# A change to a kernel

A Trainium2 kernel in raw Bass. Each change is traced through the code before it is run; then its result is given, and at the end why.

## The inputs

From the reference program:

~~~python
D_MODEL = 1024
BATCH = 1
SEQ = 512
DEPTH = 1
CHUNK = 64
RWKV_HEADS = 16
RWKV_HEAD_DIM = 64
RWKV_DIM = RWKV_HEADS * RWKV_HEAD_DIM
DECAY_LORA = 64
ICL_LORA = 64
GATE_LORA = 128
RWKV_COLS = 3 * RWKV_DIM + DECAY_LORA + ICL_LORA + GATE_LORA
RWKV_SPLITS = (RWKV_DIM, 2 * RWKV_DIM, 3 * RWKV_DIM, 3 * RWKV_DIM + DECAY_LORA, 3 * RWKV_DIM + DECAY_LORA + ICL_LORA)
GN_EPS = 64e-5
ATT_HQ = 16
ATT_HKV = 4
ATT_GROUP = ATT_HQ // ATT_HKV
ATT_DH = 64
WINDOW = 128
WINDOW_CHUNKS = WINDOW // CHUNK
Q_COLS = ATT_HQ * ATT_DH
KV_COLS = ATT_HKV * ATT_DH
QKV_COLS = Q_COLS + 2 * KV_COLS
N_BRANCH = 2
GATE_COLS = N_BRANCH * D_MODEL
IN_COLS = RWKV_COLS + QKV_COLS + GATE_COLS
D_FF = 2816
CONV_WIDTH = 3
RMS_EPS = 1e-6
NEG_INF = -1e30
kernel_name = 'hybrid_rwkv7_swa_sink_convffn'
_drawn_inputs = setup_inputs
def setup_inputs(seed: int = 0) -> dict:
    key = jax.random.key(seed)
    ks = jax.random.split(key, 32)
    f32 = jnp.float32
    L = DEPTH
    def nrm(k, shape, scale):
        return jax.random.normal(k, shape, f32) * scale
    return {
        'x': nrm(ks[0], (BATCH, SEQ, D_MODEL), 1.0),
        'norm1_g': 1.0 + nrm(ks[1], (L, D_MODEL), 0.05),
        'w_in': nrm(ks[2], (L, D_MODEL, IN_COLS), D_MODEL ** -0.5),
        'rwkv_mu': jax.random.uniform(ks[3], (L, RWKV_COLS), f32),
        'w0': jax.random.uniform(ks[4], (L, RWKV_DIM), f32, -6.0, 0.0),
        'w2': nrm(ks[5], (L, DECAY_LORA, RWKV_DIM), 0.1),
        'a0': nrm(ks[6], (L, RWKV_DIM), 0.5),
        'a2': nrm(ks[7], (L, ICL_LORA, RWKV_DIM), ICL_LORA ** -0.5),
        'g2': nrm(ks[8], (L, GATE_LORA, RWKV_DIM), GATE_LORA ** -0.5),
        'k_k': 0.85 + nrm(ks[9], (L, RWKV_DIM), 0.05),
        'k_a': 1.0 + nrm(ks[10], (L, RWKV_DIM), 0.05),
        'r_k': nrm(ks[11], (L, RWKV_HEADS, RWKV_HEAD_DIM), 0.1),
        'lnx_w': 1.0 + nrm(ks[12], (L, RWKV_DIM), 0.05),
        'lnx_b': nrm(ks[13], (L, RWKV_DIM), 0.02),
        'b_qkv': nrm(ks[14], (L, QKV_COLS), 0.02),
        'attn_sink': nrm(ks[15], (L, ATT_HQ), 1.0),
        'gate_b': nrm(ks[16], (L, GATE_COLS), 0.1),
        'w_proj_a': nrm(ks[17], (L, RWKV_DIM, D_MODEL), RWKV_DIM ** -0.5),
        'w_proj_b': nrm(ks[18], (L, Q_COLS, D_MODEL), Q_COLS ** -0.5),
        'w_out': nrm(ks[19], (L, D_MODEL, D_MODEL), D_MODEL ** -0.5),
        'norm2_g': 1.0 + nrm(ks[20], (L, D_MODEL), 0.05),
        'w_up': nrm(ks[21], (L, D_MODEL, 2 * D_FF), D_MODEL ** -0.5),
        'conv_w': nrm(ks[22], (L, CONV_WIDTH, 2 * D_FF), CONV_WIDTH ** -0.5),
        'conv_b': nrm(ks[23], (L, 2 * D_FF), 0.02),
        'w_down': nrm(ks[24], (L, D_FF, D_MODEL), D_FF ** -0.5),
        'normf_g': 1.0 + nrm(ks[25], (D_MODEL,), 0.05),
    }
def setup_inputs(seed=0):
    import zlib
    import numpy as np
    out = dict(_drawn_inputs(seed))
    spreads = {}
    factors = {'w2': 4.484,
     'k_k': 4.216,
     'k_a': 3.26,
     'lnx_w': 3.757,
     'lnx_b': 8.0,
     'b_qkv': 4.393,
     'attn_sink': 8.0,
     'gate_b': 4.425,
     'conv_b': 4.033}
    for name, (base, spread) in spreads.items():
        noise = np.random.default_rng([zlib.crc32(name.encode()), seed]).standard_normal(out[name].shape)
        drawn = base * np.exp(spread * noise) if base else spread * noise
        out[name] = __import__('jax').numpy.asarray(drawn.astype(out[name].dtype))
    for name, factor in factors.items():
        out[name] = (out[name] * factor).astype(out[name].dtype)
    return out
~~~

## The kernel

This version passes the check below. Parts that the changes do not touch are left out, as marked.

~~~python
from contextlib import ExitStack, contextmanager
import numpy as np
import concourse.bass as bass
from concourse import mybir
F32 = mybir.dt.float32
F32R = mybir.dt.float32r
F16 = mybir.dt.float16
U32 = mybir.dt.uint32
ALU = mybir.AluOpType
ACT = mybir.ActivationFunctionType
AX = mybir.AxisListType.X
P = 128
# ... lines 13 to 15 left out
NT = T // P
C = 128
HD = 64
# ... lines 19 to 22 left out
QKV = 1536
AC = 64
LEVELS = 7
CHUNK_TILE = (1, 3, 5, 7, 9, 11, 13, 15)
# ... lines 27 to 33 stand in the diff
KEY0 = 2 * PAIRS * 2 - 2
RAW, HL = 4, 2
N_AUX, N_QKV, N_RKV, N_GATE, N_PROJ, N_OUT, N_UP = 0, 2, 14, 38, 54, 70, 78
N_FILL = N_RKV + RKV_TILES
FILL_V = N_GATE - N_FILL
N_DOWN = N_UP + 2 * FT
FH = FT // 2
NARROW, WIDE = N_FILL - 3, N_PROJ + 2
EARLY_SUMS = 7
TURN_BANK = (0, 2, 4, 6, 3, 5, 7, 2)
LAST_COLS = (slice(512, 768), slice(768, 1024))
# ... lines 45 to 53 left out
def slot(n):
    return n % 2 if NARROW <= n < WIDE else n % RAW
# ... lines 56 to 72 left out
def build(nc, x, norm1_g, w_in, rwkv_mu, w0, w2, a0, a2, g2, k_k, k_a, r_k, lnx_w, lnx_b,
          b_qkv, attn_sink, gate_b, w_proj_a, w_proj_b, w_out, norm2_g, w_up, conv_w,
          conv_b, w_down, normf_g, out):
    with ExitStack() as ctx:
        def sb(name, shape, dt=F32):
            return ctx.enter_context(nc.sbuf_tensor(name, shape, dt))
# ... lines 79 to 91 left out
        causal = sb("causal", [P, 2 * C])
# ... lines 93 to 106 left out
        carrier = sb("carrier", [P, 8])
        spare = sb("spare", [P, 1])
        K = 1024
        def up_to(name, before, size, multiple, past=0):
# ... lines 111 to 115 left out
        weight_bytes = (RAW + 2 * HL) * KT * P * 4
# ... lines 117 to 120 left out
        raw = sb("raw", [P, RAW, KT, P])
        whi = sb("whi", [P, HL, KT, P], F32R)
        wlo = sb("wlo", [P, HL, KT, P], F32R)
        def over(t, name, shape, past=0):
            return nc.alloc_sbuf_tensor_at(name, shape, F32R, offset=nc.lookup_mloc(t).addr + past)
        lwh = over(raw, "lwh", [P, D], 2 * KT * P * 4)
        gwh = over(raw, "gwh", [P, D], 3 * KT * P * 4)
# ... lines 128 to 132 left out
        def size(shape, dt):
            return (int(np.prod(shape[1:])) * (2 if dt == F16 else 4) + 31) // 32 * 32
        def at(off, name, shape, dt=F32):
            assert off + size(shape, dt) <= arena_bytes, name
            return nc.alloc_sbuf_tensor_at(name, shape, dt, offset=base + off)
        def taker(off, end):
            place = [off]
            def take(name, shape, dt=F32):
                t = at(place[0], name, shape, dt)
                place[0] += size(shape, dt)
                assert place[0] <= end, name
                return t
            return take
        XHL, ZR, QR, KVR = 0, 32 * K, 80 * K, 96 * K
        WR = KVR + 2 * 2 * (T + AC) * 4
# ... lines 148 to 152 left out
        kb = at(KVR, "kb", [P, 2, AC + T])
        vb = at(KVR + 2 * (T + AC) * 4, "vb", [P, 2, AC + T])
        xt = at(ZR, "xt", [P, NT, D])
        junk = at(QR, "junk", [P, D])
        rows = at(QR + 4 * K, "rows", [P, 3, P])
        take = taker(WR, arena_bytes)
        qc = take("qc", [P, KT, AC])
        vc = take("vc", [P, 2, P])
        vtok = take("vtok", [P, 2, 2, HD])
# ... lines 162 to 170 left out
        take = taker(PREP, arena_bytes)
# ... lines 172 to 175 left out
        ar = take("ar", [P, 2, NT, 2 * C])
        bp = take("bp", [P, T])
        kp = take("kp", [P, T])
        shared = PREP + 20 * K + 32
        assert shared >= PREP + 4 * (3 * T + NT * (C + 1) + 4 * NT * C + 2 * T)
        take = taker(shared, arena_bytes)
# ... lines 182 to 185 left out
        take = taker(shared, shared + 10 * K)
# ... lines 187 to 189 left out
        take = taker(QR, KVR)
# ... lines 191 to 195 left out
        zp = take("zp", [P, P])
        yrow = take("yrow", [P, P])
        stm = take("stm", [P, 2, P])
        rkones = take("rkones", [P, P])
# ... lines 200 to 210 stand in the diff
        ybh = at(ZR + 16 * K, "ybh", [P, KT, T], F32R)
        ybl = at(ZR + 32 * K, "ybl", [P, KT, T], F32R)
        mh = at(ZR, "mh", [P, KT, T], F32R)
        ml = at(QR, "ml", [P, KT, T], F32R)
        gl = at(PREP, "gl", [P, 2, 2, T])
        gs = at(PREP + 12 * K + 32, "gs", [P, 2, 2, T])
        ta = at(KVR + 8 * K, "ta", [P, 2, T])
        who = at(KVR + 12 * K, "who", [P, 2, KT, P], F32R)
        wlo2 = at(KVR, "wlo2", [P, 2, KT, P], F32R)
# ... lines 220 to 234 left out
        junk3 = [[at(o, f"junk3_{j}{b}", [P, T]) for b, o in enumerate(pair)]
                 for j, pair in enumerate(((X1 + 16 * K, X1 + 24 * K), (X1 + 18 * K, HS + 8 * K)))]
# ... lines 237 to 251 left out
        ps = [ctx.enter_context(nc.psum_tensor(f"ps{b}", [P, T], F32)) for b in range(8)]
        loaded = [sem(f"loaded{b}") for b in range(RAW)]
        w_hi = sem("w_hi")
        w_half = sem("w_half")
        w_lo = sem("w_lo")
# ... lines 257 to 279 left out
        cleared = sem("cleared")
# ... lines 281 to 315 left out
        g_ps = sem("g_ps")
        g_ready = sem("g_ready")
# ... lines 318 to 398 left out
        def flat(ap):
            return ap.rearrange("p a b -> p (a b)")
# ... lines 401 to 404 left out
        def load_values(n, b, late=False):
# ... lines 406 to 414 left out
        def _(sp):
            def load(n, b, pieces, reuse=3):
                if reuse:
                    sp.wait_ge(w_lo, n - reuse)
# ... lines 419 to 514 left out
        def _(pool):
# ... lines 516 to 540 left out
            for b in range(2):
                for u in range(4):
                    g, ii = divmod(u, 2)
                    src = sv[b][g][ii:ii + 1].to_broadcast([HD, 2])
                    pool.dma_start(sink[b * HD:(b + 1) * HD, 2 * u:2 * u + 2], src,
# ... lines 546 to 550 left out
            for t, value in ((headones, 1.0), (headmean, 1.0 / HD)):
                chain(pool.memset(t[:, :], 0.0))
                for h in range(2):
                    chain(pool.memset(t[h * HD:(h + 1) * HD, h * HD:(h + 1) * HD], value))
            for t, first, value in ((meancols, 0, 1.0 / HD), (keycols, 2 * PAIRS * 2 - 2, 1.0)):
                chain(pool.memset(t[:, :], 0.0))
                for h in range(2):
                    chain(pool.memset(t[h * HD:(h + 1) * HD, first + h:first + h + 1], value))
            chain(pool.memset(causal[:, :], 1.0))
            for o, op in ((0, ALU.is_gt), (C, ALU.is_ge)):
                chain(pool.affine_select(out=causal[:, o:o + C], in_=causal[:, o:o + C],
# ... lines 562 to 586 left out
            pool.dma_start(lora[0:HD, :], w2[0]).then_inc(misc_in, 16)
            pool.dma_start(lora[HD:P, :], a2[0]).then_inc(misc_in, 16)
            pool.dma_start(g2s[:, :], g2[0]).then_inc(misc_in, 16)
            def attention_out(c):
                pool.wait_ge(o_done, c + 1)
                cols = slice(c * AC, (c + 1) * AC)
# ... lines 593 to 596 left out
            def remainder(n):
                pool.wait_ge(n1_ready, n + 1)
                pool.tensor_tensor(n2[:, :, :, :], gb[:, :, :, 0:C], n1[:, :, :, :], ALU.subtract)\
# ... lines 600 to 617 left out
            def weight_sums(k):
                rows, diff = wrow, wdiff
                pool.wait_ge(wrow_in, 32 * (k + 1))
                chain(pool.tensor_tensor(diff[:, :], rows[:, 0, 1, :], rows[:, 0, 0, :],
                                         ALU.subtract))
                pool.dma_start(wsum[k][:, 0], diff[:, :]).then_inc(wsum_stored, 16)
                chain(pool.tensor_tensor(rows[:, 0, 1, :], rows[:, 1, 1, :], rows[:, 0, 1, :],
                                         ALU.subtract))
                pool.dma_start(wsum[k][:, 1], rows[:, 0, 1, :]).then_inc(wsum_stored, 16)
                chain(pool.tensor_tensor(rows[:, 1, 1, :], rows[:, 0, 1, :], rows[:, 0, 0, :],
                                         ALU.add))
                chain(pool.tensor_tensor(rows[:, 1, 0, :], rows[:, 1, 0, :], rows[:, 1, 1, :],
                                         ALU.subtract))
                pool.dma_start(wsum[k][:, 2:4], rows[:, 1]).then_inc(wsum_stored, 16)
# ... lines 632 to 641 left out
            chain(pool.memset(gb[:, :, :, :], 0.0))
            own = gb[:, :, :, 0:C].rearrange("p j h t -> p (j h) t")
            pool.affine_select(out=own, in_=own, compare_op=ALU.not_equal, fill=-1.0, base=0,
                               pattern=[[0, 2 * NT], [-1, C]], channel_multiplier=1)\
                .then_inc(cleared, 1)
            def by_head(rows, c):
                return rows.rearrange("(j c) t -> c j t", j=NT)[c:c + 1].to_broadcast([HD, NT, P])
            def key_norms_in(n):
                for h in range(2):
                    pool.dma_start(kqn[h * HD:(h + 1) * HD, :].rearrange("p (j t) -> p j t", j=NT),
                                   by_head(key_rows, 2 * n + h)).then_inc(kqn_in, 16)
            def bonus_back(d):
                pool.wait_ge(std_ready, d + 1)
                pool.dma_start(bonus_rows, brow[:, :]).then_inc(brow_stored, 16)
                pool.wait_ge(brow_stored, 16 * (d + 1))
                for h in range(2):
# ... lines 658 to 663 stand in the diff
            pool.wait_ge(wsum_stored, 48 * EARLY_SUMS)
            key_norms_in(0)
            attention_out(6)
            attention_out(7)
            pool.wait_ge(ops_ready, 1)
            pool.memset(gk[:, :, :, :], 0.0).then_inc(cleared, 1)
            bonus_product(0)
            pool.wait_ge(q_stored, 16 * 8)
            pool.memset(zp[:, :], 0.0).then_inc(cleared, 1)
            key_norms_in(1)
            remainder(0)
            for n in range(1, PAIRS):
# ... lines 676 to 681 stand in the diff
                remainder(n)
                bonus_back(n - 1)
                if n < PAIRS - 1:
                    pool.wait_ge(rstd_ps, n)
# ... lines 686 to 713 left out
            pool.dma_start(gf[:, :], normf_g.rearrange("(o n) -> o n", o=1).to_broadcast([P, D]))\
# ... lines 715 to 717 left out
        def _(act):
            chain = Chain(act, act_chain)
            def split(n, b, hb, first=False, late=False):
                act.wait_ge(loaded[b], load_values(n, b, late))
                if not first:
                    act.wait_ge(slot_done, n - 1)
                act.activation(flat(whi[:, hb]), flat(raw[:, b]), ACT.Copy).then_inc(w_hi, 1)
            def split_down(t):
                n, dst, kn = N_DOWN + t, (whi, whx)[t % 4 // 2], KT // 2 if t == 3 * FH else KT
                act.wait_ge(loaded[n % RAW], load_values(n, n % RAW))
                act.wait_ge(slot_done, N_DOWN if t < 4 else n - 3)
                act.activation(flat(dst[:, t % 2, 0:kn]), flat(raw[:, n % RAW, 0:kn]), ACT.Copy)\
                    .then_inc(w_hi, 1)
# ... lines 731 to 740 left out
            for name, src in (("g1", norm1_g[0]), ("gn2", norm2_g[0]), ("mu", rwkv_mu[0]),
                              ("w0", w0[0]), ("a0", a0[0]), ("kk", k_k[0]), ("bg", gate_b[0])):
                o, n = PARAMS[name]
                act.dma_start(rows[o:o + n, 0, :], src.rearrange("(n p) -> n p", p=P))\
# ... lines 745 to 778 left out
            act.activation(lora_in[0:HD, :], mixed[0:HD, 0, :], ACT.Tanh)
            act.activation(lora_in[HD:P, :], mixed[HD:P, 0, :], ACT.Copy)
# ... lines 781 to 792 left out
            def window(c):
                act.activation(qc[:, :, :], q[:, :, bass.ds(c * AC, AC)], ACT.Copy,
                               scale=HD ** -0.5).then_inc(win_in, 1)
# ... lines 796 to 828 left out
            def exponentials_of(n):
# ... lines 830 to 833 left out
                act.activation(em[:, :].unsqueeze(2), cum[:, :, C // 2 - 1:C // 2], ACT.Exp)
# ... lines 835 to 848 left out
            def fill_out(t):
                n, bank = N_FILL + t, FILL_BANK[t % 3]
# ... lines 851 to 857 left out
            def weights(n):
                split(n, slot(n), n % HL)
            def token_copies(n):
                if n == 0:
                    act.wait_ge(cleared, 3)
                act.wait_ge(tok_ps, n * 3 + 2)
                act.activation(flat(btok), ps[3][:, :], ACT.Copy).then_inc(tok_ready, 1)
# ... lines 865 to 871 stand in the diff
                               ACT.Copy).then_inc(yh_ready, 1)
            def group(t, g):
                return t[:, 2 * g:2 * g + 2].rearrange("p j h t -> p (j h t)")
            def factor_high(dst, src):
                act.activation(dst[:, :], src[:, :], ACT.Copy).then_inc(factor_hi, 1)
            def invert(n, d, following):
# ... lines 878 to 883 left out
                for lv in range(LEVELS):
# ... lines 885 to 887 left out
                    if lv == 1 and d is None:
                        factor_high(lih, lora_in)
                        keep(z[:, 7, :], N_FILL - 1, 6, 7)
# ... lines 891 to 897 left out
                    if lv == 3:
                        fill_out(3 * n)
                        weights(N_FILL + 3 * n + 2)
# ... lines 901 to 912 left out
            def rkv(t):
                n = N_RKV + t
                if t < RKV_LOOP - 1:
                    weights(n + 2)
                keep(z[:, rkv_tile(t), :], n, t % 2, rkv_tile(t))
                if t == RKV_LOOP - 1:
                    weights(n + 2)
# ... lines 920 to 932 left out
            for t in range(RKV_LOOP):
                if t in CHUNK_TILE:
# ... lines 935 to 937 left out
                    for g in range(2):
                        act.activation(flat(pt[:, 4 * g:4 * g + 4, :]), ps[5 + g][:, :], ACT.Copy)\
                            .then_inc(pt_ready, 1)
                    if c == 6:
                        act.wait_ge(w_lo, NARROW)
# ... lines 943 to 963 left out
            weights(N_FILL + 1)
            token_copies(0)
            invert(0, None, True)
            for n in range(1, PAIRS):
                following = n < PAIRS - 1
                weights(N_FILL + 3 * n)
# ... lines 970 to 977 left out
                weights(N_FILL + 3 * n + 1)
                token_copies(n)
                invert(n, n - 1, following)
            weights(N_PROJ + 1)
# ... lines 982 to 986 left out
            act.activation(flat(ybh[:, 6:8]), flat(q67), ACT.Copy).then_inc(yh_ready, 1)
# ... lines 988 to 991 left out
            act.activation(flat(gs[:, 0]), flat(gl[:, 0]), ACT.Sigmoid).then_inc(gate_ready, 1)
# ... lines 993 to 1011 left out
            def split_out(n, dst, done):
# ... lines 1013 to 1016 left out
                act.activation(flat(dst[:, n % 2]), flat(raw[:, b]), ACT.Copy).then_inc(w_hi, 1)
# ... lines 1018 to 1122 left out
        def _(dve):
            chain = Chain(dve, dve_chain)
            def split(n, b, hb, lo=wlo, hi=whi):
                dve.wait_ge(w_hi, n + 1)
                dve.tensor_tensor(flat(lo[:, hb]), flat(raw[:, b]), flat(hi[:, hb]).bitcast(F32),
                                  ALU.subtract).then_inc(w_lo, 1)
            def lo_part(dst, src, hi, s, k):
                dve.tensor_tensor(dst, src, hi.bitcast(F32), ALU.subtract).then_inc(s, k)
# ... lines 1131 to 1139 left out
            for k in range(KT):
                dve.wait_ge(xh_ready, k + 1)
                dve.scalar_tensor_tensor(xl[:, k, :], ps[k][:, :], col["g1"][:, k:k + 1],
                                         xh[:, k, :].bitcast(F32), ALU.mult, ALU.subtract)\
# ... lines 1144 to 1163 left out
            def maxima(c):
                mask = notfirst[:, bass.ds(c * AC, P)].unsqueeze(1).to_broadcast([P, 4, P])
                dve.wait_ge(scores_ps, 2 * c + 2)
                for half in range(2):
                    last = dve.tensor_tensor(sc[:, half:8:2, :],
                                             ps[2 + half][:, :].rearrange("p (u k) -> p u k", k=P),
                                             mask, ALU.add)
# ... lines 1171 to 1174 left out
                dve.tensor_tensor(es[:, :], sink[:, :], mx[:, :], ALU.subtract)\
                    .then_inc(sc_ready, 1)
            def normalise(c):
# ... lines 1178 to 1180 left out
                dve.tensor_tensor(sc[:, :, :], sc[:, :, :],
                                  den[:, :].unsqueeze(2).to_broadcast([P, 8, P]), ALU.mult)\
# ... lines 1183 to 1190 left out
            def decays(n):
# ... lines 1192 to 1195 left out
                dve.tensor_tensor(chunks(t0[:, :]), chunks(wcum[:, :]),
                                  chunks(wcum[:, :])[:, :, C // 2 - 1:C // 2].to_broadcast(
                                      [P, NT, C]), ALU.subtract).then_inc(rel_ready, 1)
            def prepare(n):
# ... lines 1200 to 1208 left out
                def factor():
                    chain(dve.tensor_scalar(t2[:, :], t1[:, :], 1.0, pcol("ka", n), ALU.subtract,
# ... lines 1211 to 1216 left out
                def a_tilde():
                    dve.wait_ge(exps_ready, n + 1)
                    dve.scalar_tensor_tensor(ar[:, 1 - par2, :, 0:C], chunks(kkn[:, :]), -1.0,
                                             e[:, :, 0:C], ALU.mult, ALU.mult)
                    dve.tensor_tensor(carry[:, par2, 1:NT].unsqueeze(2), e[:, 0:NT - 1, C:C + 1],
                                      em[:, 1:NT].unsqueeze(2), ALU.mult)
                def r_tilde():
                    dve.tensor_tensor(ar[:, 1 - par2, :, C:2 * C], chunks(r_p), e[:, :, 1:C + 1],
                                      ALU.mult)
                def b_hat():
                    dve.tensor_tensor(bp[:, :], t1[:, :], ei[:, :], ALU.mult)
                def k_hat():
                    dve.tensor_tensor(kp[:, :], kmod[:, :], ei[:, :], ALU.mult)\
                        .then_inc(ops_ready, 1)
                return [key, rates, factor, modified, removed, a_tilde, r_tilde, b_hat, k_hat]
            def value_tokens(n):
                if n == 0:
                    dve.wait_ge(cleared, 3)
                dve.wait_ge(tok_ps, n * 3 + 1)
                chain(dve.tensor_reduce(vsum[:, :], ps[2][:, :].rearrange("p (u v) -> p u v", v=HD), AX,
                                        ALU.add))
                dve.scalar_tensor_tensor(vp[:, :, :].rearrange("p j (h v) -> p (j h) v", v=HD),
                                         vsum[:, :].unsqueeze(2).to_broadcast([P, 2 * NT, HD]),
                                         -1.0 / HD,
                                         ps[2][:, :].rearrange("p (u v) -> p u v", v=HD), ALU.mult,
                                         ALU.add).then_inc(vp_ready, 1)
            def spread(dst, src):
                return dve.tensor_copy(dst[:, :].rearrange("p (u v) -> p u v", v=HD),
                                       src[:, :].unsqueeze(2).to_broadcast([P, 2 * NT, HD]))
# ... lines 1246 to 1248 left out
                dve.wait_ge(norm_ready, 1)
                chain(dve.tensor_scalar(krow[:, :], krow[:, :], 1e-12, None, ALU.max))
                dve.reciprocal(krow[:, :], krow[:, :]).then_inc(krow_ready, 1)
            def deviations(d):
# ... lines 1253 to 1269 stand in the diff
            def scaled_output(d):
                dve.wait_ge(rstd_ps, d + 1)
                dve.wait_ge(y_scaled, d + 1)
                chain(dve.tensor_tensor(ysb[:, :], ysb[:, :], ps[6][:, :], ALU.mult))
# ... lines 1274 to 1281 left out
            def weights(n):
                split(n, slot(n), n % HL)
# ... lines 1284 to 1286 left out
            def weights_half(n, half):
                ks = slice(half * KT // 2, (half + 1) * KT // 2)
                if half == 0:
                    dve.wait_ge(w_hi, n + 1)
                last = dve.tensor_tensor(flat(wlo[:, n % HL, ks]), flat(raw[:, slot(n), ks]),
                                         flat(whi[:, n % HL, ks]).bitcast(F32), ALU.subtract)
                last.then_inc((w_half, w_lo)[half], 1)
            def fill_low(t):
                if t < FILL_V:
                    shift(z[:, RKV_TILES + t, :], N_FILL + t, FILL_BANK[t % 3], RKV_TILES + t)
            def invert(n, d, following):
                dve.wait_ge(rk_product, n + 1)
                dve.wait_ge(n1_ready, n + 1)
                dve.tensor_tensor(xx[:, :, :, :].rearrange("p j h t -> p (j h) t"),
                                  n1[:, :, :, :].rearrange("p j h t -> p (j h) t"),
                                  first_level[:, :].unsqueeze(1).to_broadcast([P, 2 * NT, C]),
                                  ALU.mult).then_inc(x_start, 1)
                for lv in range(LEVELS):
                    for g in range(2):
                        dve.wait_ge(v_ps, n * (2 * LEVELS) + (2 * lv + g + 1))
                        vg = v1[:, 2 * g:2 * g + 2].rearrange("p j h t -> p (j h t)")
                        if lv == 0:
                            yg = yy[:, 2 * g:2 * g + 2].rearrange("p j h t -> p (j h) t")
                            mask = level_mask[:, 0, :].unsqueeze(1).to_broadcast([P, 4, C])
                            dve.tensor_tensor(yg, ps[2 * g][:, :].rearrange("p (u t) -> p u t", t=C),
                                              mask, ALU.mult).then_inc(y_start, 1)
                            continue
                        n_b, m = C >> (lv + 1), 1 << lv
                        mask = low_half(level_mask[:, lv, :], lv).unsqueeze(1)\
                            .to_broadcast([P, 4, n_b, m])
                        by_unit = [low_half(t, lv).rearrange("p (u x) c -> p u x c", u=4)
                                   for t in (vg, ps[2 * g][:, :])]
                        dve.tensor_tensor(by_unit[0], by_unit[1], mask, ALU.mult)\
# ... lines 1320 to 1322 left out
                    if lv in (4, 5):
                        weights_half(N_FILL + 3 * n + 2, lv - 4)
                    if lv:
                        for g in range(2):
                            yg = low_half(yy[:, 2 * g:2 * g + 2].rearrange("p j h t -> p (j h t)"),
                                          lv)
                            dve.wait_ge(y_ps, n * (2 * LEVELS - 2) + (2 * lv - 1 + g))
# ... lines 1330 to 1335 stand in the diff
                            scaled_output(d)
                        else:
                            shift(z[:, 7, :], N_FILL - 1, 6, 7)
                    if lv == 4:
# ... lines 1340 to 1359 left out
            def scan(d, pieces):
# ... lines 1361 to 1364 left out
                for j in range(NT):
# ... lines 1366 to 1372 left out
                    if j < NT - 1:
                        dve.wait_ge(s_ps, d * (NT - 1) + j + 1)
                        dve.scalar_tensor_tensor(
                            by_head(stm[:, (j + 1) % 2, :]),
                            ps[4 + j % 2][:, 0:HD].unsqueeze(1).to_broadcast([P, 2, HD]),
# ... lines 1378 to 1380 left out
            def y_lo(t, i, order):
                dst, src, hi = ((yal, z, yah), (ybl, qb, ybh))[t]
                dve.wait_ge(yh_ready, order + 1)
                lo_part(flat(dst[:, 2 * i:2 * i + 2]), flat(src[:, 2 * i:2 * i + 2]),
                        flat(hi[:, 2 * i:2 * i + 2]), yl_ready, 1)
            def rkv(t):
                n = N_RKV + t
                weights(n + 2)
# ... lines 1389 to 1423 left out
            for piece in prep[:6]:
                piece()
            shift(z[:, rkv_tile(t), :], n, t % 2, rkv_tile(t))
            for piece in prep[6:]:
# ... lines 1428 to 1435 stand in the diff
                key, rates, factor, modified, removed, a_tilde, r_tilde, b_hat, k_hat = prepare(n)
# ... lines 1437 to 1449 stand in the diff
                dve.wait_ge(gmul_ps, d + 1)
                dve.scalar_tensor_tensor(bp[:, :], bp[:, :], pcol("lb", d), ps[3][:, :],
                                         ALU.add, ALU.mult)
            def last_output(d):
# ... lines 1454 to 1457 left out
                dve.tensor_tensor(tile(d), ysb[:, :], bp[:, :], ALU.add).then_inc(pair_done, 1)
# ... lines 1459 to 1461 left out
            scan(PAIRS - 1, {("first",): [lambda: weights(N_PROJ + 1)],
# ... lines 1463 to 1467 left out
                             (2, "u"): [lambda: y_lo_of(flat(ybl[:, 6:8]), flat(q67),
                                                        flat(ybh[:, 6:8]), 6)],
# ... lines 1470 to 1476 left out
            weights(N_PROJ + 2)
            y_lo_of(yal[:, 7, :], z[:, 7, :], yah[:, 7, :], 8)
            def projections(i, first=False):
                for u in range(4):
# ... lines 1481 to 1489 left out
                    else:
# ... lines 1491 to 1496 left out
                        lo_part(ml[:, bass.ds(m, 1), :], ta[:, u // 2, :].unsqueeze(1),
# ... lines 1498 to 1501 left out
            def with_x(j, half):
# ... lines 1503 to 1508 left out
                cols = slice(half * T, (half + 1) * T)
                dve.tensor_tensor(x1[:, j, cols], ps[2 * j + half][:, :], x1[:, j, cols],
                                  ALU.add).then_inc(ps_free, 1)
            def normed_low(m):
                dve.wait_ge(xnh_ready, m + 1)
                dve.scalar_tensor_tensor(xnl[:, m, :], ps[TURN_BANK[m]][:, :],
                                         col["gn2"][:, m:m + 1], xnh[:, m, :].bitcast(F32),
                                         ALU.mult, ALU.subtract).then_inc(xnl_ready, 1)
# ... lines 1517 to 1534 left out
            dve.tensor_copy(rs1[:, :].rearrange("p (j c) -> p j c", c=P),
                            stat[:, 4:8].unsqueeze(2).to_broadcast([P, NT, P]))\
# ... lines 1537 to 1540 left out
            def split_a(k):
                dve.wait_ge(hs_hi, k + 1)
                dve.tensor_tensor(har[:, k], ha[:, k], hsh[:, k % 2].bitcast(F32), ALU.subtract)\
                    .then_inc(hs_lo, 1)
            def split_b(k):
                dve.wait_ge(hb_hi, k + 1)
                dve.tensor_tensor(hbr[:, k], hb[:, k], har[:, k, 0:3].bitcast(F32), ALU.subtract)\
                    .then_inc(hb_lo, 1)
            def split_down(t):
                n, kn = N_DOWN + t, KT // 2 if t == 3 * FH else KT
                hi, lo = ((whi, wlo), (whx, wlx))[t % 4 // 2]
                dve.wait_ge(w_hi, n + 1)
                dve.tensor_tensor(flat(lo[:, t % 2, 0:kn]), flat(raw[:, n % RAW, 0:kn]),
                                  flat(hi[:, t % 2, 0:kn]).bitcast(F32), ALU.subtract)\
                    .then_inc(w_lo, 1)
            def sums(i, second):
# ... lines 1557 to 1559 left out
                if not second:
                    dve.wait_ge(h_ready, i * 2 + 2)
                    chain(dve.tensor_tensor(a[1], a[3], b[1], ALU.add))
                    chain(dve.tensor_tensor(a[3], a[0], a[3], ALU.subtract))
                else:
                    chain(dve.tensor_tensor(a[2], a[1], a[0], ALU.subtract))
                    dve.tensor_tensor(b[2], b[0], a[2], ALU.subtract).then_inc(hsum_ready, 1)
# ... lines 1567 to 1711 left out
        def _(pe):
            class Tile:
# ... lines 1714 to 1716 left out
                def __call__(self, count):
                    n, hb, o = self.n, self.n % HL, ps[self.bank][:, :]
                    for _ in range(count):
# ... lines 1720 to 1722 left out
                        if k == (KT // 2 if self.half else 0):
                            pe.wait_ge(w_lo, n + 1)
# ... lines 1725 to 1733 left out
            class Split:
# ... lines 1735 to 1737 left out
                def high(self, count):
                    o, hi = ps[self.bank][:, :], self.src[0]
                    for _ in range(count):
                        k, part = divmod(self.m, 2)
                        if self.m == 0:
                            pe.wait_ge(w_lo, self.n + 1)
# ... lines 1744 to 1754 left out
            def product(n, hb, bank, hi, lo, kn=KT, first=True, last=True, tile_n=None, ready=None):
                pe.wait_ge(w_lo, n + 1)
# ... lines 1757 to 1769 left out
            pe.transpose(ps[7][:, 0:KT], rows[0:KT, 0, :], ident[0:KT, 0:KT]).then_inc(par_t, 1)
# ... lines 1771 to 1789 left out
            for i, n in enumerate(PAR_ROWS):
                ins = pe.transpose(ps[7][:, o:o + n], rows[0:n, i, :], ident[0:n, 0:n])
                o += n
            ins.then_inc(par_t, 1)
            pe.wait_ge(w_hi, 2)
            for k in range(KT):
                for part in (xh, xl):
                    pe.matmul(ps[1][:, :], whi[:, 1, k, :], part[:, k, :],
                              start=k == 0 and part is xh, stop=False)
            pe.wait_ge(w_lo, 2)
            for k in range(KT):
                ins = pe.matmul(ps[1][:, :], wlo[:, 1, k, :], xh[:, k, :], start=False,
# ... lines 1802 to 1807 left out
            def attention_scores(c):
                pe.wait_ge(win_in, c + 1)
                for t in range(0, 8, 2):
                    for half in range(2):
                        hs = slice(half * HD, (half + 1) * HD)
                        ins = pe.matmul(ps[2 + half][:, t // 2 * P:(t // 2 + 1) * P],
                                        qc[hs, t:t + 2, :].rearrange("p a b -> p (a b)"),
                                        kb[hs, t // 4, c * AC:c * AC + P], start=True, stop=True)
# ... lines 1816 to 1822 left out
            def attention_values(c):
# ... lines 1824 to 1826 left out
                for u in range(8):
# ... lines 1828 to 1831 left out
                    hs = slice(half * HD, (half + 1) * HD)
                    ins = pe.matmul(ps[7][hs, o * AC:(o + 2) * AC], vtok[:, g, half, :],
# ... lines 1834 to 1843 left out
            def small_products(n, banks=(6, 5)):
                cols = slice(n * P, (n + 1) * P)
                parts = ((lora, lora_in),) if n == 0 else ((lwh, lih), (lwh, lil), (lwl, lih))
                for part, (w, moving) in enumerate(parts):
                    for h in range(2):
                        hs = slice(h * HD, (h + 1) * HD)
                        ins = pe.matmul(ps[banks[h]][:, :], w[hs, cols], moving[hs, :],
# ... lines 1851 to 1882 left out
            def gate(d, bank=5):
                o, cols = ps[bank][:, :], slice(d * P, (d + 1) * P)
# ... lines 1885 to 1897 left out
            def turned_var(d):
                pe.wait_ge(std_ready, d + 1)
                pe.transpose(ps[6][:, P:2 * P], yrow[:, :], ident[:, :]).then_inc(std_ps, 1)
            def scores(n, d, fill):
# ... lines 1902 to 1933 stand in the diff
                def y_written(g, lv):
                    if lv == 1:
                        pe.wait_ge(y_start, n * 2 + g + 1)
                    else:
# ... lines 1938 to 1946 left out
                for lv in range(LEVELS):
# ... lines 1948 to 1987 left out
                    if lv == 6 and following:
                        if d is not None:
                            pe.wait_ge(pair_done, n)
                        else:
                            pe.wait_ge(ps_free, N_FILL)
# ... lines 1993 to 2005 left out
                pe.wait_ge(ps_free, N_FILL + 3 * n + 2)
                for hs, h in zip(halves, range(2)):
                    for qs in halves:
                        ins = pe.matmul(ps[4][qs, hs], gk[:, 0, h, qs], vp[:, 0, hs], start=True,
# ... lines 2010 to 2021 left out
            def scan(d, fill):
                heads = halves
                def output(j, parts):
                    yb = ps[6][:, j * C:(j + 1) * C]
                    for part in parts:
                        for hs, h in zip(heads, range(2)):
                            lhs, rhs = {"v": (vp[:, j, hs], gk[:, j, h, C:2 * C]),
                                        "s": (stm[:, j % 2, hs], ar[:, 1 - d % 2, j, C:2 * C]),
                                        "u": (up[:, j % 2, hs], gb[:, j, h, C:2 * C])}[part]
                            ins = pe.matmul(yb[hs, :], lhs, rhs, start=part == ("s" if j else "v"),
# ... lines 2032 to 2035 left out
                def chunk_values(j, h):
                    for qs in halves:
                        pe.matmul(zb[qs, heads[h]], gk[:, j, h, qs], vp[:, j, heads[h]],
                                  start=h == 0, stop=False)
                def state(j, tokens, values, start=False, stop=False):
                    for hs in heads:
                        ins = pe.matmul(ps[4 + j % 2][hs, 0:HD], tokens[:, hs], values[:, hs],
                                        start=start, stop=stop)
                    return ins
                for j in range(NT):
                    ub = ps[5 - j % 2][:, 0:P]
                    if j:
                        fill((j, "state"))
                        pe.wait_ge(s_ready, d * (NT - 1) + j)
                        for qs in halves:
                            ins = pe.matmul(zb[qs, :], ar[:, 1 - d % 2, j, qs], stm[:, j % 2, :],
# ... lines 2052 to 2203 left out
            for k in range(KT - 2):
                pe.wait_ge(w_lo, N_OUT + k + 1)
# ... lines 2206 to 2212 left out
            pe.wait_ge(w_lo, N_OUT + KT)
# ... lines 2214 to 2264 left out
            for k in range(FH):
                for side in range(2):
                    t = 2 * k + side
                    pe.wait_ge(w_lo, N_DOWN + t + 1)
# ... lines 2269 to 2279 left out
            for k in range(FH):
                t = 2 * FH + k
                pe.wait_ge(w_lo, N_DOWN + t + 1)
# ... lines 2283 to 2297 left out
            for m in range(4):
                pe.wait_ge(w_lo, N_DOWN + 3 * FH + m + 1)
# ... lines 2300 to 2304 left out
            for half in range(2):
                for m in (4, 5):
                    if half == 0:
                        pe.wait_ge(w_lo, N_DOWN + 3 * FH + m + 1)
# ... lines 2309 to 2326 left out
~~~

## The check

Each version is built for the chip and then run in the instruction-level simulator with its race detector on. The run must end, and the outputs must be finite and agree with the reference within bounds. A version can fail by a data race, a semaphore race, a deadlock, NaN or inf, wrong values, a read of memory that it has not written, or a refusal by the build. The simulator fills memory that was never written with NaN and refuses most reads of bytes that still belong to an earlier tile.

## Change 1, to the kernel above

~~~diff
--- before.py
+++ after.py
@@ -27,7 +27,8 @@
 RKV_TILES = 17
 RKV_LOOP = RKV_TILES - 1
 FILL_BANK = (7, 4, 7)
-SCORE_BANK = (0, 1, 2, 3, 4, 5, 0, 1)
+LATE_BANK = ((2, 3), (4, 5))
+EARLY_BANK = (0, 1)
 WARM = 24
 HALF_EXP = float(-0.5 * np.exp(-0.5))
 NEG = -1e30
@@ -200,11 +201,12 @@
         brow = take("brow", [P, P])
         lih = take("lih", [P, T], F32R)
         take = taker(KVR, PREP)
-        gb = take("gb", [P, NT, 2, 2 * C])
+        gg = take("gg", [P, NT, 2, 2, 2, C])
+        gb, gk = (gg[:, 2 * i:2 * i + 2].rearrange("p x e h q t -> p (x e) h (q t)")
+                  for i in range(2))
         gst = take("gst", [P, 2, T])
         xx = take("xx", [P, NT, 2, C], F16)
         ysb = take("ysb", [P, T])
-        gk = take("gk", [P, NT, 2, 2 * C])
         rkcols = take("rkcols", [P, P // NT])
         yah = at(XHL, "yah", [P, KT, T], F32R)
         yal = at(XHL + 16 * K, "yal", [P, KT, T], F32R)
@@ -658,6 +660,11 @@
                     pool.dma_start(z[h * HD:(h + 1) * HD, d + 8, :]
                                    .rearrange("p (j t) -> p j t", j=NT),
                                    by_head(bonus_rows, h)).then_inc(bonus_in, 16)
+            def low_weights(n):
+                pool.wait_ge(w_hi, n + 1)
+                pool.wait_ge(w_lo, n)
+                pool.tensor_tensor(flat(wlo[:, n % HL]), flat(raw[:, slot(n)]),
+                                   flat(whi[:, n % HL]).bitcast(F32), ALU.subtract).then_inc(w_lo, 1)
             pool.wait_ge(krow_ready, 1)
             pool.dma_start(key_rows, krow[:, :]).then_inc(krow_stored, 16)
             pool.wait_ge(krow_stored, 16)
@@ -676,6 +683,7 @@
                 if n == PAIRS - 1:
                     for i in range(3):
                         attention_back(i)
+                low_weights(N_FILL + 3 * n)
                 bonus_product(n)
                 if 3 * n - 1 >= FILL_V:
                     gate_out(3 * n - 1 - FILL_V)
@@ -865,7 +873,7 @@
                 act.wait_ge(tok_ps, n * 3 + 3)
                 act.activation(flat(ktok), ps[1][:, :], ACT.Copy).then_inc(tok_ready, 1)
             def score_copy(n):
-                act.wait_ge(g_ready, n * 8 + 4)
+                act.wait_ge(g_ready, n * 8 + 6)
                 act.activation(n1[:, :, :, :], gb[:, :, :, 0:C], ACT.Copy).then_inc(n1_ready, 1)
             def hi_part(dst, src, i):
                 act.activation(flat(dst[:, 2 * i:2 * i + 2]), flat(src[:, 2 * i:2 * i + 2]),
@@ -1253,17 +1261,38 @@
                 dve.wait_ge(std_ps, d + 1)
                 chain(dve.reciprocal(by_token(ystd[:, :]), by_token(ps[6][:, P:2 * P])))
                 spread(ysq, ystd).then_inc(vex_ready, 1)
-            def masked(n, f):
-                j0, h = (f % 4) // 2 * 2, f % 2
-                dst = (gb, gk)[f // 4][:, j0:j0 + 2, h, :]
+            def two_parts(t, ts):
+                return t.rearrange("p (q t) -> p q t", q=2)[:, :, ts]
+            def predicated(dst, mask, scores, f):
+                dve.memset(carrier[:, f:f + 1], 0.0)
+                dve.copy_predicated(dst, mask.bitcast(U32).unsqueeze(1)
+                                    .to_broadcast([mask.shape[0], NT, 2, C // 2]), scores)\
+                    .then_inc(g_ready, 1)
+            def late_masked(n, i, h):
+                f = 6 * i + h
                 if n == 0:
-                    dve.wait_ge(cleared, 1 + f // 4)
+                    dve.wait_ge(cleared, 1 + i)
                 dve.wait_ge(g_ps, n * 8 + f + 1)
-                dve.memset(carrier[:, f:f + 1], 0.0)
-                dve.copy_predicated(dst, causal[:, :].bitcast(U32).unsqueeze(1)
-                                    .to_broadcast([P, 2, 2 * C]),
-                                    ps[SCORE_BANK[f]][:, :].rearrange("p (j t) -> p j t", j=2))\
-                    .then_inc(g_ready, 1)
+                predicated((gb, gk)[i][:, :, h, :].rearrange("p j (q t) -> p j q t", q=2)
+                           [:, :, :, C // 2:], two_parts(causal[:, :], slice(C // 2, C)),
+                           ps[LATE_BANK[i][h]][:, :].rearrange("p (j q t) -> p j q t", j=NT, q=2), f)
+            def early_masked(n, h, e):
+                if n == 0:
+                    dve.wait_ge(cleared, 2)
+                dve.wait_ge(g_ps, n * 8 + 6)
+                predicated(gg[0:HD, :, e, h, :, 0:C // 2],
+                           two_parts(causal[0:HD, :], slice(0, C // 2)),
+                           ps[EARLY_BANK[h]][e * HD:(e + 1) * HD, :]
+                           .rearrange("p (x q t) -> p x q t", x=NT, q=2), 2 + 2 * h + e)
+            def masked(n, i):
+                if i:
+                    late_masked(n, 1, i - 1)
+                    return
+                for h in range(2):
+                    late_masked(n, 0, h)
+                for h in range(2):
+                    for e in range(2):
+                        early_masked(n, h, e)
             def add_bonus(d):
                 dve.wait_ge(bonus_ps, 1)
                 chain(dve.tensor_tensor(bp[:, :], tile(d + 16), ps[2][:, :], ALU.mult))
@@ -1330,6 +1359,8 @@
                             dve.tensor_tensor(yg, low_half(ps[2 * g][:, :], lv), yg, ALU.add)\
                                 .then_inc(y_ready[g], 1)
                     if lv in (1, 2):
+                        if lv == 1 and n:
+                            dve.wait_ge(w_lo, N_FILL + 3 * n + 1)
                         weights_half(N_FILL + 3 * n + 1, lv - 1)
                     if lv == 3:
                         if d is not None:
@@ -1428,8 +1459,8 @@
                 piece()
             attention_copy(7)
             weights(n + 2)
-            for f in range(8):
-                masked(0, f)
+            for i in range(3):
+                masked(0, i)
             value_tokens(0)
             invert(0, None, True)
             for n in range(1, PAIRS):
@@ -1437,13 +1468,11 @@
                 scan(n - 1, {("first",): [key], (0, "u"): [rates], (0, "s"): [factor],
                              (1, "u"): [modified], (1, "s"): [removed], (2, "u"): [a_tilde],
                              (2, "s"): [r_tilde], (3, "z"): [b_hat], (3, "u"): [k_hat]})
-                weights(N_FILL + 3 * n)
                 fill_low(3 * n - 1)
-                for f in range(6):
-                    masked(n, f)
+                masked(n, 0)
                 deviations(n - 1)
-                for f in range(6, 8):
-                    masked(n, f)
+                for i in range(1, 3):
+                    masked(n, i)
                 value_tokens(n)
                 invert(n, n - 1, n < PAIRS - 1)
             def gated_bonus(d):
@@ -1902,32 +1931,46 @@
                 pe.wait_ge(ops_ready, n + 1)
                 if n == 0:
                     pe.wait_ge(ps_free, N_FILL - 1)
-                for f in range(0, 8, 2):
-                    src, j0 = (bp, kp)[f // 4], f % 4
-                    if f == 6:
-                        pe.wait_ge(g_ready, n * 8 + 2)
-                    for j in range(j0, j0 + 2):
-                        for h in range(2):
-                            hs = slice(h * HD, (h + 1) * HD)
-                            ins = pe.matmul(ps[SCORE_BANK[f + h]][:, (j - j0) * 2 * C:
-                                                                  (j - j0 + 1) * 2 * C],
-                                            src[hs, j * C:(j + 1) * C], ar[hs, 1 - n % 2, j, :],
+                rows = [slice(h * HD, (h + 1) * HD) for h in range(2)]
+                def both(hs, j, ts):
+                    return ar[hs, 1 - n % 2, j, :].rearrange("p (q t) -> p q t", q=2)[:, :, ts]
+                def late(i):
+                    src = (bp, kp)[i]
+                    for j in range(NT):
+                        for h, hs in enumerate(rows):
+                            ins = pe.matmul(ps[LATE_BANK[i][h]][:, j * C:(j + 1) * C]
+                                            .rearrange("p (q t) -> p q t", q=2),
+                                            src[hs, j * C:(j + 1) * C], both(hs, j, slice(HD, C)),
                                             start=True, stop=True)
-                            if j > j0:
+                            if j == NT - 1:
                                 ins.then_inc(g_ps, 1)
+                late(0)
+                for i, src in enumerate((bp, kp)):
+                    for jj in range(2):
+                        o = (2 * i + jj) * C
+                        for e in range(2):
+                            j = 2 * jj + e
+                            for h, hs in enumerate(rows):
+                                ins = pe.matmul(ps[EARLY_BANK[h]][e * HD:(e + 1) * HD, o:o + C]
+                                                .rearrange("p (q t) -> p q t", q=2),
+                                                src[hs, j * C:j * C + HD], both(hs, j, slice(0, HD)),
+                                                start=True, stop=True)
+                                if i and jj:
+                                    ins.then_inc(g_ps, 1)
+                late(1)
                 if d is not None:
                     norm_var(d)
                 fill("scores")
                 if d is not None:
                     turned_var(d)
-                pe.wait_ge(g_ready, n * 8 + 3)
+                pe.wait_ge(g_ready, n * 8 + 1)
                 turned(2, z[:, n + 16, :]).then_inc(tok_ps, 1)
-                pe.wait_ge(g_ready, n * 8 + 4)
+                pe.wait_ge(g_ready, n * 8 + 2)
                 turned(3, bp).then_inc(tok_ps, 1)
                 if d is not None:
                     deviations(d)
                 fill("centred")
-                pe.wait_ge(g_ready, n * 8 + 8)
+                pe.wait_ge(g_ready, n * 8 + 6)
                 turned(1, kp).then_inc(tok_ps, 1)
             halves = [slice(h * HD, (h + 1) * HD) for h in range(2)]
             def invert(n, d, following, fill):
~~~

### Trace

1. The diff, hunk by hunk.
- Constants: `SCORE_BANK` gives way to `LATE_BANK` ((2,3),(4,5)) and `EARLY_BANK` (0,1).
- Allocation: `gb` and `gk` become views of `gg` [P,4,2,2,2,C]; `gst`, `xx`, `ysb` move up.
- Pool: new `low_weights` (waits `w_hi`, `w_lo`; reads `raw`, `whi`; writes `wlo`; increments `w_lo`), called at the top of each trip.
- ACT: `score_copy` waits `g_ready` n*8+6.
- DVE: `masked` splits into late and early predicated copies (`gg`, `causal`, `carrier`, banks 0-5, `g_ps`, `g_ready`, `cleared`).
- DVE `invert`: new wait `w_lo` ≥ N_FILL+3n+1 at lv 1.
- DVE main loop: three `masked` calls; `weights(N_FILL + 3 * n)` removed.
- PE `scores`: late(0), early block, late(1); new `g_ready` waits 1, 2, 6.

2. Space and views. `gb` and `gk` were each 4·2·256·4 = 8192 bytes; `gg` is 4·2·2·2·128·4 = 16384, the same total, so `rkcols` keeps its place. With x = 2i+jj and j = 2jj+e, `gb` = x 0..1 and (x e) = j; steps 1024 and 512 elements merge. `gg` is first written by the memsets of `gb` and `gk`, counted by `cleared` 1 and 2. `gk` now starts at KVR+8K, the bytes where `gst` and `xx` stood. Could the `gk` memset hit a live buffer? `kb` and `vb` cover KVR to KVR+9216, so the first 1024 bytes of `gk` overlap `vb`. The memset follows `attention_out(7)`, which opens with `pool.wait_ge(o_done, c + 1)` = 8, and `pool.wait_ge(ops_ready, 1)`. The increment of `o_done` is left out; its name places it after the last values product. The printed waits put the memset after the attention. The earlier users of the new `gst` and `xx` bytes are left out.

3. Layout of the scores. late(i): output columns j·128..(j+1)·128 as (q,t=64), all 128 partitions, moving operand `ar[hs, ., j]` columns 64..127 of each q. The DVE reads the bank as (j q t) = 4·2·64 = 512 and writes t ≥ 64. These match. Early: stationary `src[hs, j*C:j*C+HD]` gives 64 key rows, output on partitions e·64.., columns o = (2i+jj)·128 = x·128. The DVE reads (x q t) and writes `gg[0:HD, :, e, h, :, 0:64]`, which is x, q, t. These match too. The block of key rows 64..127 by t < 64 is never written now. With keys on partitions and `is_gt`/`is_ge` masks it is the masked-out block, so it keeps the memset zero; its `-1` diagonal does not fall there. The `affine_select` pattern itself is left out.

4. PSUM use on PE. Head h has row tile h·64 and bank index h in both blocks, so two row tiles never share a bank. Every matmul has `start=True, stop=True`; clearing bits harms no open group among them. Each of banks 0-5 is written once per trip, so the removed `g_ready` n*8+2 wait, which guarded reuse of banks 0 and 1, has nothing left to guard.

5. `g_ps` counts. late(0) increments at j = 3 for h = 0, 1: values 1, 2. The early block increments `if i and jj`: e and h give four, values 3..6. late(1): 7, 8. The total is 8 per trip. DVE waits: late(0,h) f+1 = 1, 2; early waits 6, after all early matmuls; late(1,h) f = 6, 7 waits 7, 8. For n = 0, 1, 7 the bases are 0, 8, 56. The Trainium skill, "TensorE: Matmul & The Clock Gate", states that matmuls complete in program order, so each count covers its bank.

6. `g_ready` counts. DVE order: bank 2 (1), bank 3 (2), early four (3..6), bank 4 (7), bank 5 (8). `turned(2)` waits 1, `turned(3)` waits 2, `turned(1)` waits 6: each after the reads of its bank (bank 1 is read by copies 5 and 6). `score_copy` needs all of `gb`: copies 1..6, and it waits 6. The old wait for 8 is gone. Does PE touch banks 4 or 5 before copies 7 and 8? `FILL_BANK` includes 4, and PE `invert` and `small_products` use 4 and 5. DVE `invert` increments `x_start` and `y_start` after both copies in its queue, and `value_tokens` increments `vp_ready` there too. The PE lines that place the bank-4 fill are left out; the old code also reached `fill("centred")` with bank 4 possibly unread (wait 4 only, copy 5), so that fill cannot be on bank 4 without its own wait.

7. Operand legality. The copies now have three free dims; the Trainium skill, "SBUF — State Buffer", gives operands a 4-D layout, so they fit if this instruction takes it; the skill does not say. For e = 1 the SBUF operands `dst` and `mask` both start at partition 0 and only the PSUM input starts at 64. The skill's "VectorE: DVE Perf Modes" page says the back end compares start partitions of SBUF inputs, which agree here. `carrier` columns: 0, 1, 2..5, 6, 7, all within 8. Pool writes `wlo`, declared F32R, from SBUF only; whether Pool may write F32R is not printed.

8. `w_lo` with two engines. N_FILL = 31, tile m = 31+3n: 34 at n = 1, 52 at n = 7. Pool waits `w_lo` ≥ m, which DVE supplies with tile m−1 (lv 5 of `invert(n-1)`), then raises it to m+1. DVE waits ≥ m+1 at lv 1 before tile m+1, whose half 1 raises it to m+2. Can another increment meet a wait? Value 35 comes only from Pool, since DVE's next increment sits behind `dve.wait_ge(w_lo, N_FILL + 3 * n + 1)`. The increments form one chain. For n = 0, tile 31 comes from `weights(n + 2)` on DVE itself.

9. Data for `low_weights`. `w_hi` ≥ m+1 covers `whi`, and through ACT's `loaded` wait covers `raw`. Overwriting `wlo[:, m % 2]` needs tile m−2 consumed: ACT's split waits `slot_done` ≥ m−1 before raising `w_hi`. Reload of `raw` waits on `w_lo` in `load`, which the Pool increment raises on completion. All three accesses are ordered.

10. Deadlock? Pool reaches `low_weights(m)` after trip n−1: `remainder(n-1)`, `bonus_back(n-2)`, the `rstd_ps` ≥ n−1 wait, all met before or within `invert(n-1)`. ACT issues `weights(N_FILL + 3 * n)` at the top of trip n, needing only the load and `slot_done`. `bonus_product(n)` now stands behind it, and DVE needs `rk_product` only in `invert(n)`. `attention_back` precedes it at n = 7; its waits are left out. PE's `fill("scores")` waits `w_lo` ≥ m+1, which depends on nothing later in PE's queue. No printed cycle appears.

11. Weighing. No fault is certain. Possible ones, by order of meeting: a build refusal of the three-dim or partition-shifted `copy_predicated` or of the Pool F32R write; then a race on the moved `gk` bytes or on banks 4 and 5. The riskiest new access is Pool's write of `wlo`, closed by `pool.wait_ge(w_hi, n + 1)`. The forecast is a pass.

Verdict before the run: it passes the check (chance of passing: 66 in 100).

### Result

The version passed the check. It also gave the right result on a Trainium2 chip.

## Why change 1 passed

A near version was refused at a read of bytes that conflict with another tensor:

~~~text
RuntimeError: Attempt to read data for sbuf tensor gb_109 (id: 98) accessed memory that's potentially conflicting with
  - gg_111 (line 138, 
~~~

From that version to this one:

~~~diff
--- before.py
+++ after.py
@@ -202,7 +202,7 @@
         lih = take("lih", [P, T], F32R)
         take = taker(KVR, PREP)
-        gb = take("gb", [P, NT, 2, 2 * C])
-        gk = take("gk", [P, NT, 2, 2 * C])
-        gg = at(KVR, "gg", [P, NT, 2, 2, 2, C])
+        gg = take("gg", [P, NT, 2, 2, 2, C])
+        gb, gk = (gg[:, 2 * i:2 * i + 2].rearrange("p x e h q t -> p (x e) h (q t)")
+                  for i in range(2))
         gst = take("gst", [P, 2, T])
         xx = take("xx", [P, NT, 2, C], F16)
~~~

`early_masked` writes through `gg[0:HD, :, e, h, :, 0:C // 2]`, while the memsets, `late_masked`, `score_copy`, `remainder` and the PE matmuls reach the same bytes as `gb` and `gk`. This holds because `gb, gk = (gg[:, 2 * i:2 * i + 2].rearrange(...) ...)` makes both names views of one tensor. With j = 2·jj + e, steps of 1024 and 512 elements merge into `(x e)`, and each half is 8192 of the 16384 bytes.

The near version took `gb` and `gk` as separate tensors and laid `gg = at(KVR, "gg", ...)` over them. The early copies then wrote under `gg`, and a later read under `gb` was refused: `gb_109` conflicting with `gg_111`. The message does not name the reader. It is likely `score_copy`, which reads `gb[:, :, :, 0:C]` once `g_ready` reaches 6.

The rule comes from the check and the message, not from a skill page: the simulator refuses most reads, under one tensor, of bytes last written under another. The passing kernel also overlaps tensors, `gg` over `kb` and `vb`. There each memset rewrites its 8192-byte half as part of `gg` before that half is first read; `affine_select` already reads the `gb` half before the memset of `gk`. The near version's addresses are identical, so its fault is likely the checker's alone; on a chip it was not run.

The trace in hindsight. Step 2 decided it: `gb` and `gk` are views, first written by memsets. It fell short in "the bytes where `gst` and `xx` stood": the old `ysb` stood there too, and from `WR` = KVR+9216 `gk` also covers `qc`, `vc` and `vtok`.

Step 4 is false in "Each of banks 0-5 is written once per trip": `turned` rewrites banks 2, 3 and 1, behind `g_ready` 1, 2 and 6. Only the score matmuls fill each once.

Step 6's "cannot be on bank 4 without its own wait" was a guess. The old DVE order read banks 4 and 5 before `deviations(n - 1)`, the new one after, and the PE lines are left out. Steps 2, 3 and 10 also leaned on left-out lines.

The build and the chip run settle step 7's legality doubts. The race detector reported nothing on `gk` or banks 4 and 5.

To carry over. When a change needs a second shape over an existing SBUF buffer that is in use under both shapes, check that both are views of one tensor, or that every byte is rewritten under the reading name before it is read. When score banks are reassigned, recount each semaphore value against the copy that reads that bank.
